# A change to a kernel

A Trainium2 kernel in Tile for eight cores. Each change is traced through the code before it is run; then its result is given, and at the end why.

## The inputs

From the reference program:

~~~python
D_MODEL = 1024
BATCH = 1
SEQ = 2048
DEPTH = 1
GRID_W = 64
CTX_LEN = 256
N_HEADS_A = 8
HEAD_DIM_A = 128
WIDTH_A = N_HEADS_A * HEAD_DIM_A
QKV_CONV = 3
CHUNK = 64
WIDTH_B = 1024
N_GROUPS_B = 8
CONV_B = 3
N_DIR = 2
SPLIT_SIZES = (3 * WIDTH_A, WIDTH_A, 2 * N_DIR * N_HEADS_A, WIDTH_B, WIDTH_B, WIDTH_B, WIDTH_B, D_MODEL, D_MODEL)
IN_COLS = sum(SPLIT_SIZES)
DN_ALPHA = (2.0 * DEPTH) ** 0.25
DN_BETA = (8.0 * DEPTH) ** -0.25
LN_EPS = 1e-5
RMS_EPS = 1e-6
L2_EPS = 1e-6
kernel_name = "hybrid_gdn_shortconv_dit_block"
_first_inputs = setup_float32
~~~

The reference program's inputs, by name, type and shape, before any split over the cores:

~~~text
x: bfloat16 [1, 2048, 1024]
c: bfloat16 [1, 1024]
ctx: bfloat16 [1, 256, 1024]
c_ctx: bfloat16 [1024]
w_mod: bfloat16 [1, 1024, 3072]
b_mod: bfloat16 [1, 3072]
w_in: bfloat16 [1, 1024, 10272]
b_in: bfloat16 [1, 10272]
conv_qkv_w: bfloat16 [1, 3, 3072]
a_log: bfloat16 [1, 2, 8]
dt_bias: bfloat16 [1, 2, 8]
o_norm_w: bfloat16 [1, 128]
conv_b_w: bfloat16 [1, 3, 1024]
conv_b_b: bfloat16 [1, 1024]
w_a: bfloat16 [1, 1024, 1024]
w_b: bfloat16 [1, 1024, 1024]
w_out: bfloat16 [1, 1024, 1024]
ln_g: bfloat16 [1, 1024]
ln_b: bfloat16 [1, 1024]
~~~

## The kernel

This version passes the check below. Parts that the changes do not touch are left out, as marked.

~~~python
import math
import concourse.bass as bass
import concourse.tile as tile
from concourse import mybir
BF = mybir.dt.bfloat16
F32 = mybir.dt.float32
ACTF = mybir.ActivationFunctionType
ALU = mybir.AluOpType
GROUP = [list(range(8))]
LN_EPS = 1e-5
RMS_EPS = 1e-6
L2_EPS = 1e-6
ALPHA = 2.0 ** 0.25
def input_shard_spec():
    return {"w_mod": (None, None, ("core_a", "core_b", "hbm"))}
def kernel(tc, ins, outs):
    nc = tc.nc
    out = outs[0]
    x, c, ctx, c_ctx = ins["x"], ins["c"], ins["ctx"], ins["c_ctx"]
    w_mod, b_mod, w_in, b_in = ins["w_mod"], ins["b_mod"], ins["w_in"], ins["b_in"]
    conv_qkv_w, a_log, dt_bias = ins["conv_qkv_w"], ins["a_log"], ins["dt_bias"]
    o_norm_w, conv_b_w, conv_b_b = ins["o_norm_w"], ins["conv_b_w"], ins["conv_b_b"]
    w_a, w_b, w_out, ln_g, ln_b = ins["w_a"], ins["w_b"], ins["w_out"], ins["ln_g"], ins["ln_b"]
    V, A, P, G, SY = nc.vector, nc.scalar, nc.tensor, nc.gpsimd, nc.sync
# ... lines 25 to 27 left out
    NOSYNC = mybir.DependencyInfo(mybir.DependencyClass.NoSync, mybir.DependencyReason.DATA)
    es = ExitStack()
    with es:
        const = es.enter_context(tc.sbuf_pool(name="const", bufs=1))
        big = es.enter_context(tc.sbuf_pool(name="big", bufs=1))
        wst = es.enter_context(tc.sbuf_pool(name="wst", bufs=4))
        tmp = es.enter_context(tc.sbuf_pool(name="tmp", bufs=2))
        psB = es.enter_context(tc.psum_pool(name="psB", bufs=2))
        psG = es.enter_context(tc.psum_pool(name="psG", bufs=2))
        psR = es.enter_context(tc.psum_pool(name="psR", bufs=2))
# ... lines 38 to 40 left out
        def next_phase(name):
            i = A.preload_act_table_set(name)
            for q in phases[-1]:
                tc.add_manual_dep(i.ins, q.name, NOSYNC, reason="act table order")
            phases.append([i.ins])
        def ph(i):
            tc.add_manual_dep(i.ins, phases[-1][0].name, NOSYNC, reason="act table order")
            phases[-1].append(i.ins)
            return i
        LNEXP, SILU = "natural_log_exp_and_others", "silu_and_others"
        next_phase(LNEXP)
        esM = ExitStack()
        pm = esM.enter_context(tc.sbuf_pool(name="pm", bufs=1, side="right"))
        esA = ExitStack()
        pa = esA.enter_context(tc.sbuf_pool(name="pa", bufs=1))
        prm0 = const.tile([32, 128], BF, name="prm0")
        prm = const.tile([128, 128], BF, name="prm")
        onesb = const.tile([128, 128], BF, name="onesb")
        ident = const.tile([128, 128], BF, name="ident")
# ... lines 60 to 62 left out
        xo = pa.tile([128, 2, 1024], BF, name="xo")
        co = pa.tile([32, 1024], BF, name="co")
        wm = wst.tile([128, 8, 384], BF, name="wm", tag="wB")
        wA = pa.tile([128, 8, 4, 128], BF, name="wA")
        wab32 = const.tile([128, 8, 32], BF, name="wab32")
        al_b = const.tile([128, 2, 8], BF, name="al_b")
        dt_b = const.tile([128, 2, 8], BF, name="dt_b")
        bab_b = const.tile([128, 4, 8], BF, name="bab_b")
        A.dma_start(out=prm0[0:8, :], in_=c[0, :].rearrange("(r f) -> r f", f=128))
        SY.dma_start(out=xo[:, 0], in_=x[0, ds((pid + (pid // 4) * 8) * 128, 128), :])
        A.dma_start(out=prm0[8:16, :], in_=c_ctx[:].rearrange("(r f) -> r f", f=128))
        SY.dma_start(out=co[:], in_=ctx[0, ds(pid * 32, 32), :])
        A.dma_start(out=prm0[16:19, :], in_=b_mod[0, ds(pid * 384, 384)].rearrange("(r f) -> r f", f=128))
        SY.dma_start(out=wm[:], in_=w_mod[0].rearrange("(k p) n -> p k n", p=128))
        SY.dma_start(out=xo[:, 1], in_=x[0, ds((pid + 4) * 128, 128), :])
        G.dma_start(out=prm[33:81, :], in_=b_in[0, 4128:10272].rearrange("(r f) -> r f", f=128))
        G.dma_start(out=prm[19:23, :], in_=b_in[0, 0:4096].rearrange("(s c) -> s c", c=1024)[:, ds(pid * 128, 128)])
        G.dma_start(out=prm[23:32, :], in_=conv_qkv_w[0].rearrange("i (s c) -> (i s) c", c=1024)[:, ds(pid * 128, 128)])
        G.dma_start(out=prm[32:33, :], in_=o_norm_w[:, :])
        G.dma_start(out=prm[81:105, :], in_=conv_b_w[0].rearrange("i (r f) -> (i r) f", f=128))
        G.dma_start(out=prm[105:113, :], in_=conv_b_b[0, :].rearrange("(r f) -> r f", f=128))
        G.dma_start(out=al_b[:], in_=a_log[0].flatten().partition_broadcast(128).rearrange("p (d h) -> p d h", h=8))
        G.dma_start(out=dt_b[:], in_=dt_bias[0].flatten().partition_broadcast(128).rearrange("p (d h) -> p d h", h=8))
        G.dma_start(out=bab_b[:], in_=b_in[0, 4096:4128].partition_broadcast(128).rearrange("p (j h) -> p j h", h=8))
        segw = lambda s: w_in[0, :, 4128 + s * 1024:4128 + (s + 1) * 1024]
        def wload(src, h, after=None):
            w = wst.tile([128, 8, 512], BF, name="wB", tag="wB")
            if after is not None:
                V.tensor_copy(w[0:1, 0, 0:1], after)
            SY.dma_start(out=w[:], in_=src[:, h * 512:h * 512 + 512].rearrange("(k p) n -> p k n", p=128))
            return w
# ... lines 94 to 97 left out
        ones_ms = const.tile([128, 128], BF, name="ones_ms")
        onesf = const.tile([128, 128], F32, name="onesf")
        ut = const.tile([128, 128], F32, name="ut")
        lt = const.tile([128, 128], F32, name="lt")
        sel = const.tile([128, 3, 128], BF, name="sel")
        masks = const.tile([128, 3, 128], BF, name="masks")
        mbd = const.tile([128, 4, 32], BF, name="mbd")
        E16 = const.tile([128, 16, 32], BF, name="E16")
# ... lines 106 to 112 left out
        R6 = const.tile([128, 12, 128], BF, name="R6")
        G.memset(R6[:], 0.0)
        mneg = const.tile([128, 4, 128], BF, name="mneg")
        zb_ = pa.tile([128, 2, 128], BF, name="zb_")
# ... lines 117 to 119 left out
        s8 = pa.tile([128, 16, 8], BF, name="s8")
        s32 = pa.tile([128, 4, 32], BF, name="s32")
        def same(dst, nb, B):
            G.affine_select(dst[:], onesb[:].rearrange("p (b f) -> p b f", f=B), [[-B, nb], [0, B]], ALU.is_ge, 0.0, base=0, channel_multiplier=1)
            G.affine_select(dst[:], dst[:], [[B, nb], [0, B]], ALU.is_ge, 0.0, base=B - 1, channel_multiplier=-1)
# ... lines 125 to 132 left out
        e1 = pa.tile([128, 32], F32, name="e1")
        V.tensor_reduce(e1[:], ident[:].rearrange("p (b f) -> p f b", f=32), mybir.AxisListType.X, ALU.add)
        V.tensor_copy(E16[:], e1[:].unsqueeze(1).to_broadcast([128, 16, 32]))
        epsln = const.tile([128, 4], F32, name="eps")
# ... lines 137 to 140 left out
        def ln_stats(src, np_, nm):
            st = tmp.tile([128, 2, 6], F32, name="st", tag="st")
            for i in range(2):
                V.bn_stats(st[:np_, i, :], src[:, i * 512:(i + 1) * 512])
            mv = tmp.tile([128, 4], F32, name="mv", tag="mv")
            V.bn_aggr(mv[:np_, 0:2], st[:np_])
            ph(A.activation(mv[:np_, 2:3], mv[:np_, 1:2], ACTF.Ln, bias=epsln[:np_, 0:1]))
            ph(A.activation(mv[:np_, 3:4], mv[:np_, 2:3], ACTF.Exp, scale=-0.5))
            return mv
        nTO = pa.tile([128, 8, 160], BF, name="nTO")
        nTM = pa.tile([128, 8, 128], BF, name="nTM")
        nO = pa.tile([128, 8, 8, 160], BF, name="nO")
        nM = pm.tile([128, 8, 8, 128], BF, name="nM")
        n_sb = pa.tile([128, 3, 1024], BF, name="n_sb")
        def normed(i, src, np_, mv):
            V.tensor_scalar(n_sb[:np_, i, :], src, mv[:np_, 0:1], mv[:np_, 3:4], ALU.subtract, ALU.mult)
            pt = psR.tile([128, 8, 128], BF, name="pt", tag="r")
            for k in range(8):
                P.transpose(pt[:, k, :np_], n_sb[:np_, i, k * 128:(k + 1) * 128], ident[:np_, :np_])
            return pt
        def gather(dst, src, stream):
            with tc.collective(replica_groups=GROUP, shared_outs=[dst[:]], sems=1, stream=stream) as cc:
                (recv,) = cc.sems
                inc = cc.remote_dma_broadcast_einops(dst[:], src[:], remote_sem=recv, repeat="R p k t -> S p R k t")
                cc.wait_inc(recv, inc, acquire=[dst[:]])
        ET = mybir.EngineType
        with tc.manual_schedule(engines={ET.DVE, ET.Activation, ET.PE}):
            mvO = ln_stats(xo[:, 0, :], 128, 0)
            pp = psG.tile([128, 128], BF, name="pp", tag="g")
            P.transpose(pp[:, 0:19], prm0[0:19, :], ident[0:19, 0:19])
            pcm = const.tile([128, 32], F32, name="pcm")
            V.tensor_copy(pcm[:, 0:19], pp[:, 0:19])
            sc_e = const.tile([128, 16], F32, name="sc_e")
# ... lines 174 to 177 left out
            scb = const.tile([128, 8, 2], BF, name="scb")
            V.tensor_mul(scb[:].rearrange("p k j -> p j k"), sc_e[:].rearrange("p (j k) -> p j k", j=2),
                         pcm[:, 0:16].rearrange("p (j k) -> p j k", j=2))
            mps = psG.tile([128, 3, 2], F32, name="mps", tag="g")
# ... lines 182 to 184 left out
            modT = const.tile([128, 3, 2], F32, name="modT")
            modi = V.tensor_add(modT[:], mps[:], pcm[:, 16:19].unsqueeze(2).to_broadcast([128, 3, 2]))
            mod = const.tile([128, 8, 3, 2], F32, name="mod")
# ... lines 188 to 203 left out
        pp = psG.tile([128, 128], BF, name="pp", tag="g")
        P.transpose(pp[:], prm[:], ident[:])
        pc = const.tile([128, 128], F32, name="pc")
        V.tensor_copy(pc[:], pp[:])
        pch = const.tile([128, 80], F32, name="pch")
        V.tensor_scalar(pch[:], pc[:, 33:113], 0.5, None, ALU.mult)
        sc1 = const.tile([128, 8, 2], F32, name="sc1")
        V.tensor_scalar(sc1[:], modf[:, 8:16, :], 1.0, None, ALU.add)
        shb = const.tile([128, 8, 2], BF, name="shb")
        V.tensor_copy(shb[:], modf[:, 0:8, :])
        wab = const.tile([128, 8, 4], BF, name="wab")
        late = lambda i: tc.add_manual_dep(i.ins, modi.ins.name, NOSYNC, reason="startup order")
        late(V.tensor_copy(wab[:].unsqueeze(3), wab32[:].rearrange("p k (j h) -> p k j h", h=8)[:, :, :, ds(pid, 1)]))
        sml = const.tile([128, 8], F32, name="sml")
# ... lines 218 to 222 left out
        def colblocks(src, mov, fn, after=None):
            for h in range(2):
                w = src[h] if isinstance(src, list) else wload(src, h, after)
                for j in range(0, 4, 2):
                    ps = psB.tile([128, 2, 256], F32, name="ps", tag="mm")
                    for jj in range(2):
                        for k in range(8):
                            P.matmul(ps[:, jj], w[:, k, (j + jj) * 128:(j + jj + 1) * 128], mov[:, k, :], start=(k == 0), stop=(k == 7))
                    with tc.high_priority():
                        fn(4 * h + j, ps)
        bia = lambda s, j: pc[:, 33 + s * 8 + j:34 + s * 8 + j]
        biah = lambda s, j: pch[:, s * 8 + j:s * 8 + j + 1]
        zsB = big.tile([128, 8, 256], BF, name="zsB", tag="zsB")
        tg = [big.tile([128, 8, 256], BF, name=f"tg{i}") for i in range(2)]
        wX = pm.tile([128, 8, 4, 128], BF, name="wX")
        wC = pa.tile([128, 8, 3, 128], BF, name="wC")
        wabm = const.tile([128, 2, 8, 4], BF, name="wabm")
# ... lines 240 to 245 left out
        bps = psG.tile([128, 4, 2], F32, name="bps", tag="g")
# ... lines 247 to 249 left out
        biasA = const.tile([128, 4, 2], F32, name="biasA")
        V.tensor_add(biasA[:], bps[:], pc[:, 19:23].unsqueeze(2).to_broadcast([128, 4, 2]))
        babp = psG.tile([128, 2, 4], F32, name="babp", tag="g")
# ... lines 253 to 255 left out
        bab = const.tile([128, 2, 4], F32, name="bab")
        V.tensor_add(bab[:], babp[:], sml[:, 4:8].unsqueeze(1).to_broadcast([128, 2, 4]))
        hB = big.tile([128, 8, 256], BF, name="hB", tag="hB")
# ... lines 259 to 261 left out
        nC = pa.tile([128, 8, 8, 32], BF, name="nC")
        nci = V.tensor_copy(nC[:], nO[:, :, :, 0:32].rearrange("p r k t -> p k r t"))
        tc.add_manual_dep(nci.ins, wxi.ins.name, NOSYNC, reason="startup order")
        abp = psS.tile([128, 18, 4], F32, name="abp", tag="s")
# ... lines 266 to 275 left out
        qkv = big.tile([128, 3, 2304], BF, name="qkv")
        zs = big.tile([128, 2048], BF, name="zs")
        cw = lambda s, i: pc[:, 23 + 3 * i + s:24 + 3 * i + s]
        dgw = pm.tile([128, 3, 3, 128], BF, name="dgw")
# ... lines 280 to 282 left out
        ux = [pm.tile([128, 8, 66], BF, name=f"ux{i}") for i in range(6)]
        uc = [pa.tile([128, 258], BF, name=f"uc{i}") for i in range(3)]
        for t in ux + uc:
            G.memset(t[:], 0.0)
        def conv(s, dst, u, n, pool, tag):
            pv = pool.tile([128, 512], F32, name="pv", tag=tag)
            o = pv[:, 0:n] if n == 256 else pv[:].rearrange("p (r t) -> p r t", t=64)
            for i in range(3):
                mv_ = u[:, i:i + n] if n == 256 else u[:, :, i:i + 64]
                P.matmul(o, dgw[:, s, i], mv_, start=(i == 0), stop=(i == 2))
            ph(A.activation(dst, pv[:, 0:n], ACTF.Silu))
        later = []
        def proj_ctx():
            for s in range(3):
                ps = psG.tile([128, 512], F32, name="ps", tag="g")
                for k in range(8):
                    P.matmul(ps[:, 0:256].rearrange("p (r t) -> p r t", t=32), wC[:, k, s, :], nC[:, k], start=(k == 0), stop=(k == 7))
                A.activation(uc[s][:, 1:257], ps[:, 0:256], ACTF.Identity, bias=biasA[:, s, 1:2])
                later.append((qkv[:, s, 0:256], s, uc[s], 256))
        uxn = [0]
        def act_add(o, i_, b_):
            A.activation(o, i_, ACTF.Identity, bias=b_)
        def dve_add(o, i_, b_):
            V.tensor_scalar(o, i_, b_, None, ALU.add)
        def proj(src, sl0, off, ch0, pool, tag, addb, direct=False):
            for s in range(4):
                ps = pool.tile([128, 512], F32, name="ps", tag=tag)
                for k in range(8):
                    P.matmul(ps[:].rearrange("p (r t) -> p r t", t=128), wX[:, k, s, :], src[:, sl0:sl0 + 4, k, off:off + 128],
                             start=(k == 0), stop=(k == 7))
                if s == 3:
                    zv = zs[:, ch0 * 128:ch0 * 128 + 512]
                    if direct:
                        ph(A.activation(zv, ps[:], ACTF.Silu, bias=biasA[:, 3, 0:1]))
                        continue
                    with tc.high_priority():
                        addb(zv, ps[:], biasA[:, 3, 0:1])
                    later.append((zv, None, None, 512))
                    continue
                u = ux[uxn[0] % 6]
                uxn[0] += 1
                with tc.high_priority() if not direct else ExitStack():
                    addb(u[:, :, 1:65], ps[:].rearrange("p (r t) -> p r t", t=64), biasA[:, s, 0:1])
                later.append((qkv[:, s, 256 + ch0 * 128:256 + ch0 * 128 + 512], s, u, 512))
                if direct:
                    convs(True)
        def dve_conv(sg, dst, u):
            t0 = tmp.tile([128, 8, 64], BF, name="t0", tag="sq")
            V.tensor_scalar(t0[:], u[:, :, 0:64], cw(sg, 0), None, ALU.mult)
            t1 = tmp.tile([128, 8, 64], BF, name="t1", tag="rn")
            V.scalar_tensor_tensor(t1[:], u[:, :, 1:65], cw(sg, 1), t0[:], ALU.mult, ALU.add)
            dv = dst.rearrange("p (r t) -> p r t", t=64)
            V.scalar_tensor_tensor(dv, u[:, :, 2:66], cw(sg, 2), t1[:], ALU.mult, ALU.add)
            ph(A.activation(dst, dst, ACTF.Silu))
        def convs(dve=False):
            for dst, sg, u, n in later:
                if dve:
                    dve_conv(sg, dst, u)
                    continue
                if u is None:
                    ph(A.activation(dst, dst, ACTF.Silu))
                else:
                    conv(sg, dst, u, n, psR, "r")
            later.clear()
        proj_ctx()
        lg_in = const.tile([128, 2, 9, 4], F32, name="lg_in")
# ... lines 349 to 357 left out
        def ct(nm, shape=(128, 72), dt=F32):
            return (const if nm == "sp" else pa).tile(list(shape), dt, name=nm)
        ab_, ee, ss, s2, ac, sp = ct("ab_"), ct("ee"), ct("ss"), ct("s2"), ct("ac"), ct("sp")
# ... lines 361 to 373 left out
        gg = const.tile([128, 9, 4], F32, name="gg")
        for d in range(2):
            V.tensor_scalar(gg[:, :, 2 * d:2 * d + 2], spv[:, 0, :, 2 * d:2 * d + 2], sml[:, d:d + 1], -1.0, ALU.mult, ALU.mult)
        gcp = psS.tile([128, 2, 9, 4], F32, name="gcp", tag="s")
# ... lines 378 to 380 left out
        gc = const.tile([128, 2, 36], F32, name="gc")
        V.tensor_copy(gc[:], gcp[:].rearrange("p a b t -> p a (b t)"))
        nbj = const.tile([128, 36], F32, name="nbj")
        spb = sp[:, 36:72]
        V.scalar_tensor_tensor(nbj[:], gc[:, 0], -1.0, spb, ALU.mult, ALU.subtract)
        prt = const.tile([128, 3, 3, 12], BF, name="prt")
        res = const.tile([128, 3, 12], F32, name="res")
# ... lines 388 to 393 left out
        pt = psS.tile([128, 128], BF, name="ptr", tag="s")
        P.transpose(pt[:108, :], prt[:].rearrange("p g a s -> p (g a s)"), ident[:])
        rw = const.tile([108, 128], BF, name="rw")
        V.tensor_copy(rw[:], pt[:108, :])
        for g in range(3):
            SY.dma_start(out=R6[32 * g:32 * g + 3], in_=rw[36 * g:36 * g + 36, :])
        next_phase(SILU)
        convs()
        for sl0, ch0 in ((0, 0), (4, 12)):
            proj(nO, sl0, 32, ch0, psG, "g", act_add, True)
        next_phase(LNEXP)
        esA.close()
        gb = es.enter_context(tc.sbuf_pool(name="gb", bufs=1, reuse_waits="tile"))
        gd = es.enter_context(tc.sbuf_pool(name="gd", bufs=2, reuse_waits="tile"))
        def l2norm(c0, n, pool, tag):
            for s in (1, 0):
                sl = qkv[:, s, c0:c0 + n]
                sq = tmp.tile([128, 512], BF, name="sq", tag="sq")
                V.tensor_mul(sq[:, :n], sl, sl)
                ps = pool.tile([128, 512], F32, name="ps", tag=tag)
                P.matmul(ps[:, :n], onesb[:], sq[:, :n], start=True, stop=True)
                lg = tmp.tile([128, 512], F32, name="lg", tag="lg", bufs=1)
                ph(A.activation(lg[:, :n], ps[:, :n], ACTF.Ln, bias=epsln[:, 1:2]))
                rn = tmp.tile([128, 512], BF, name="rn", tag="rn")
                if s == 0:
                    ph(A.activation(rn[:, :n], lg[:, :n], ACTF.Exp, scale=-0.5, bias=epsln[:, 3:4]))
                else:
                    ph(A.activation(rn[:, :n], lg[:, :n], ACTF.Exp, scale=-0.5))
                V.tensor_mul(sl, sl, rn[:, :n])
        for c0, n in ((0, 256), (256, 512), (256 + 1536, 512)):
            l2norm(c0, n, psG, "g")
        ex = const.tile([128, 3, 36], F32, name="ex")
        V.tensor_sub(ex[:, 1], gc[:, 1], gc[:, 0])
        V.tensor_sub(ex[:, 1], ex[:, 1], sp[:, 36:72])
        ph(A.activation(ex[:, 1], ex[:, 1], ACTF.Exp))
        ph(A.activation(ex[:, 0], gc[:, 0], ACTF.Exp))
        ph(A.activation(ex[:, 2], gc[:, 1], ACTF.Exp))
        GP = gb.tile([128, 18, 2, 128], BF, name="GP")
        QT = qkv[:, 0, :].rearrange("p (c t) -> p c t", t=128)
        KT = qkv[:, 1, :].rearrange("p (c t) -> p c t", t=128)
        VT = qkv[:, 2, :].rearrange("p (c t) -> p c t", t=128)
        Kt, Vt = KT, VT
        def chunkset(c0):
            ps = psR.tile([128, 2, 2, 128], F32, name="psg", tag="r")
            for i in range(2):
                P.matmul(ps[:, i], KT[:, c0 + i, :], qkv[:, 0:2, (c0 + i) * 128:(c0 + i + 1) * 128], start=True, stop=True)
            A.copy(GP[:, c0:c0 + 2], ps[:])
            pt = psR.tile([128, 2, 2, 128], BF, name="pt2", tag="r")
            for i in range(2):
                P.transpose(pt[:, 0, i, :], KT[:, c0 + i, :], ident[:])
                P.transpose(pt[:, 1, i, :], VT[:, c0 + i, :], ident[:])
            A.copy(qkv[:, 1:3, c0 * 128:(c0 + 2) * 128], pt[:].rearrange("p a i t -> p a (i t)"))
        done = set()
        def need(cs):
            for c0 in cs:
                if c0 not in done:
                    done.add(c0)
                    chunkset(c0)
        OTO = gb.tile([128, 8, 128], BF, name="OTO")
        OTM = gb.tile([128, 8, 128], BF, name="OTM")
        def oslot(ch):
            xc = ch - 2
            if 4 <= xc < 12:
                return OTM[:, xc - 4]
            return OTO[:, xc if xc < 4 else xc - 8]
        seen = set()
        Sf = [None, None]
        Sb = [None, None]
        def chunk_of(b, t):
            if b == 0:
                return t % 2
            return 2 * b + t if t < 2 else 18 - 2 * b + (t - 2)
        SBS = [[0, 1, 2], [3, 4, 5, 6], [7, 8]]
        def pidx(nb, bi, t):
            return (t // 2) * 2 * nb + bi * 2 + t % 2
        def cut(ap, stride, off, dstep, count, n):
            return bass.AP(ap.tensor, ap.offset + off, [list(ap.ap[0]), [dstep - off, 2], [stride, count], [1, n]])
        def lowcut(ap, stride, off, dstep, count, n):
            return bass.AP(ap.tensor, ap.offset, [list(ap.ap[0]), [dstep + off, 2], [stride, count], [1, n]])
        def prep(sb):
            D = {}
            q = sb % 2
            gq = g2 if q else gb
            for bi, b in enumerate(SBS[sb]):
                s0 = 4 * b
                cf, cb = chunk_of(b, 0), chunk_of(b, 2)
                need([cf, cb])
                rows = R6[:, 4 * (b % 3):4 * (b % 3) + 4, :]
                ps = psR.tile([128, 4, 128], F32, name="dif", tag="r")
                if b > 0:
                    P.matmul(ps[:], sel[:, b // 3], rows, start=True, stop=True)
                    EG = gd.tile([128, 4, 128], BF, name="EG", tag="EG")
                    ph(A.activation(EG[:], ps[:], ACTF.Exp))
                    ps = psR.tile([128, 4, 128], F32, name="dif", tag="r")
                P.matmul(ps[:], sel[:, b // 3], rows, start=True, stop=False)
                P.matmul(ps[:], ident[:], mneg[:], start=False, stop=True)
                DB = gd.tile([128, 4, 128], BF, name="DB", tag="DB")
                for t in range(4):
                    ph(A.activation(DB[:, t], ps[:, t], ACTF.Exp, bias=nbj[:, s0 + t:s0 + t + 1]))
                NT = gd.tile([128, 4, 128], BF, name="NT", tag="NT")
                PD = gq.tile([128, 4, 128], BF, name="PD", tag=f"PD{bi}{q}")
                QG = gq.tile([128, 4, 128], BF, name="QG", tag=f"QG{bi}{q}")
                hs = [(slice(0, 2), cf), (slice(2, 4), cb)]
                for h, c0 in hs:
                    V.tensor_mul(NT[:, h], GP[:, c0:c0 + 2, 1], DB[:, h])
                nm = gq.tile([128, 3, 4, 128], BF, name="nm", tag=f"nm{bi}{q}")
                V.tensor_mul(nm[:, 0], NT[:], masks[:, 0, :].unsqueeze(1).to_broadcast([128, 4, 128]))
                for m in (1, 2):
                    G.tensor_mul(nm[:, m], NT[:], masks[:, m, :].unsqueeze(1).to_broadcast([128, 4, 128]))
                if b > 0:
                    for h, c0 in hs:
                        V.tensor_mul(PD[:, h], GP[:, c0:c0 + 2, 0], DB[:, h])
                        V.tensor_mul(QG[:, h], QT[:, c0:c0 + 2], EG[:, h])
                D[bi] = (nm, PD, QG, nm[:, 0], nm[:, 1])
            return D
        D = prep(0)
        fill = tc.high_priority(offset=-200000)
        fill.__enter__()
        proj(nM, 0, 0, 4, psB, "mm", dve_add)
        proj(nM, 4, 0, 8, psB, "mm", dve_add)
        xin_ = big.tile([128, 8, 256], BF, name="xin_", tag="e1")
        def f_x(j, ps):
            for jj in range(2):
                act_add(xin_[:, j + jj], ps[:, jj], bia(0, j + jj))
        colblocks(segw(0), hB, f_x, nTM[0:1, 0, 0:1])
        fill.__exit__(None, None, None)
        next_phase(SILU)
        convs()
        next_phase(LNEXP)
        fill = tc.high_priority(offset=-200000)
        fill.__enter__()
        ub = big.tile([128, 8, 4, 66], BF, name="ub", tag="e2")
        G.memset(ub[:], 0.0)
        cz = big.tile([128, 8, 256], BF, name="cz", tag="cz")
        def f_c(j, ps):
            for jj in range(2):
                q = j + jj
                V.scalar_tensor_tensor(ub[:, q, :, 1:65], ps[:, jj].rearrange("p (r t) -> p r t", t=64), bia(2, q),
                                       xin_[:, q].rearrange("p (r t) -> p r t", t=64), ALU.add, ALU.mult)
            p2 = psB.tile([128, 2, 256], F32, name="ps", tag="mm")
            for jj in range(2):
                q = j + jj
                dgb = tmp.tile([128, 3, 128], BF, name="dgb", tag="dgb")
                G.tensor_mul(dgb[:], ident[:].unsqueeze(1).to_broadcast([128, 3, 128]),
                             pc[:, 81 + q:98 + q:8].unsqueeze(2).to_broadcast([128, 3, 128]))
                for i in range(3):
                    P.matmul(p2[:, jj].rearrange("p (r t) -> p r t", t=64), dgb[:, i], ub[:, q, :, i:i + 64], start=(i == 0), stop=(i == 2))
                act_add(cz[:, q], p2[:, jj], pc[:, 105 + q:106 + q])
        colblocks(segw(2), hB, f_c, nTM[0:1, 0, 0:1])
        yb = cz
        def f_b(j, ps):
            for jj in range(2):
                V.scalar_tensor_tensor(yb[:, j + jj], ps[:, jj], bia(1, j + jj), cz[:, j + jj], ALU.add, ALU.mult)
        colblocks(segw(1), hB, f_b)
        fill.__exit__(None, None, None)
        esM.close()
        esQ = ExitStack()
        g2 = esQ.enter_context(tc.sbuf_pool(name="g2", bufs=1, side="right", reuse_waits="tile"))
        def kstage(sb, D):
            for e in range(2):
                for bi, b in enumerate(SBS[sb]):
                    s0 = 4 * b
                    for h, c0 in ((slice(0, 2), chunk_of(b, 0)), (slice(2, 4), chunk_of(b, 2))):
                        G.tensor_mul(D[bi][3 + e][:, h], Kt[:, c0:c0 + 2],
                                     ex[:, e, s0 + h.start:s0 + h.stop].unsqueeze(2).to_broadcast([128, 2, 128]))
        def xstage(sb, D):
            nb = len(SBS[sb])
            ns = 4 * nb
            def packed_mm(m, rhs, lhs=None):
                ps = psP.tile([128, ns, 32], F32, name="pk", tag="pk")
                for bi in range(nb):
                    for t in range(4):
                        i = pidx(nb, bi, t)
                        P.matmul(ps[:, i, :], D[bi][0][:, m, t, :] if lhs is None else lhs[:, i].rearrange("p a b -> p (a b)"),
                                 rhs[:, i, :], start=True, stop=True)
                return ps
            X = gb.tile([128, ns, 32], BF, name="X", tag="X")
            for it in range(7):
                ps = packed_mm(0, X if it else E16[:, 0:ns])
                if it == 0:
                    V.tensor_add(X[:], ps[:], E16[:, 0:ns])
                else:
                    n = 7 - it
                    a_ = [lowcut(z, 8, 8 - n, 64 * nb, 8 * nb, n) for z in (X[:], ps[:], E16[:])]
                    V.tensor_add(a_[0], a_[1], a_[2])
            XT = gb.tile([128, ns, 32], BF, name="XT", tag="XT")
            V.transpose(XT[:], X[:])
            ps = packed_mm(1, X)
            N2 = gb.tile([128, ns, 32], BF, name="N2", tag="N2")
            A.copy(N2[:], ps[:])
            def expand(src, nm):
                o = gb.tile([128, ns, 4, 32], BF, name=nm, tag=nm)
                V.tensor_mul(o[:], src[:].unsqueeze(2).to_broadcast([128, ns, 4, 32]),
                             mbd[:].unsqueeze(1).to_broadcast([128, ns, 4, 32]))
                return o
            N2b = expand(N2, "NXb")
            F = gb.tile([128, ns, 32], BF, name="F", tag="F")
            for it in range(3):
                ps = packed_mm(0, F if it else XT, N2b)
                if it == 0:
                    V.tensor_add(F[:], ps[:], XT[:])
                else:
                    n = 24 - 8 * it
                    a_ = [cut(z, 32, 32 - n, 64 * nb, 2 * nb, n) for z in (F[:], ps[:], XT[:])]
                    V.tensor_add(a_[0], a_[1], a_[2])
            X32 = gb.tile([128, ns, 32], BF, name="X32", tag="X32")
            V.transpose(X32[:], F[:])
            X32b = expand(X32, "NXb")
            Fb = expand(F, "Fb")
            kstage(sb, D)
            return X32b, Fb
        def tstage(sb, D, X32b, Fb):
            bs = SBS[sb]
            nb = len(bs)
            X32v = X32b[:].rearrange("p i a b -> p i (a b)")
            Fbv = Fb[:].rearrange("p i a b -> p i (a b)")
            N3s, T3s, UWs, QEs, ATs = [], [], [], [], []
            for bi in range(nb):
                nm = D[bi][0]
                ps = psG.tile([128, 4, 128], F32, name="n3p", tag="g")
                for t in range(4):
                    P.matmul(ps[:, t], nm[:, 2, t, :], X32v[:, pidx(nb, bi, t), :], start=True, stop=True)
                N3 = gb.tile([128, 4, 128], BF, name="N3", tag=f"N3{bi}")
                A.copy(N3[:], ps[:])
                N3s.append(N3)
                T3s.append(gb.tile([128, 4, 128], BF, name="T3", tag=f"T3{bi}"))
            for it in range(3):
                n = 128 if it == 0 else 128 - 32 * (it + 1)
                o = 128 - n
                for bi in range(nb):
                    N3, T3 = N3s[bi], T3s[bi]
                    fb0 = Fbv[:, 2 * bi, :]
                    fsrc = bass.AP(fb0.tensor, fb0.offset + o, [list(fb0.ap[0]), [2 * nb * 128 - o, 2], [128, 2], [1, n]])
                    ps = psG.tile([128, 4, 128], F32, name="f3p", tag="g")
                    for t in range(4):
                        cs = slice(o, 128) if t < 2 else slice(0, n)
                        P.matmul(ps[:, t, cs], N3[:, t, :], T3[:, t, cs] if it else Fbv[:, pidx(nb, bi, t), :], start=True, stop=True)
                    V.tensor_add(cut(T3[:], 128, o, 256, 2, n), cut(ps[:], 128, o, 256, 2, n), fsrc)
            for bi in range(nb):
                b, T3, KG = bs[bi], T3s[bi], D[bi][3]
                UW = gb.tile([128, 2, 4, 128], BF, name="UW", tag=f"UW{bi}")
                UWs.append(UW)
                psu = psG.tile([128, 4, 128], F32, name="psw", tag="g")
                for t in range(4):
                    P.matmul(psu[:, t], T3[:, t, :], KG[:, t, :], start=True, stop=True)
                A.copy(UW[:, 1], psu[:])
                psu = psG.tile([128, 4, 128], F32, name="psu", tag="g")
                for t in range(4):
                    P.matmul(psu[:, t], T3[:, t, :], Vt[:, chunk_of(b, t), :], start=True, stop=True)
                A.copy(UW[:, 0], psu[:])
            for bi in range(nb):
                b, UW = bs[bi], UWs[bi]
                nm, PD, QG, KG, KD = D[bi]
                AT = gb.tile([128, 4, 128], BF, name="AT", tag=f"T3{bi}")
                QE = gb.tile([128, 4, 128], BF, name="QE", tag=f"N3{bi}")
                psu = psG.tile([128, 4, 128], F32, name="psk", tag="g")
                for t in range(4) if b else (1, 2):
                    P.matmul(psu[:, t], UW[:, 1, t, :], KD[:, t, :], start=True, stop=True)
                ts_ = slice(0, 4) if b else slice(1, 3)
                A.mul(AT[:, ts_], psu[:, ts_], -1.0)
                if b > 0:
                    psu = psG.tile([128, 4, 128], F32, name="psq", tag="g")
                    for t in range(4):
                        P.matmul(psu[:, t], UW[:, 1, t, :], PD[:, t, :], start=True, stop=True)
                    V.tensor_sub(QE[:], QG[:], psu[:])
                for stp in range(2):
                    for d in range(2):
                        scan(b, stp, d, UW, PD, QE, KD, AT)
        SC = psS.tile([128, 2, 2, 128], F32, name="SC", tag="s")
        def scan(b, stp, d, UW, PD, QE, KD, AT):
# ... lines 664 to 679 left out
            first = Sb[d] is None
            P.matmul(pst, KD[:, t, :], UW[:, 0, t, :], start=True, stop=first)
            if not first:
                P.matmul(pst, AT[:, t, :], Sb[d][:], start=False, stop=True)
            nb = gd.tile([128, 128], BF, name="Sb", tag=f"Sb{d}")
            nf = gd.tile([128, 128], F32, name="Sf", tag=f"Sf{d}")
            if first:
                V.tensor_copy(nf[:], pst)
            else:
                V.scalar_tensor_tensor(nf[:], Sf[d][:], ex[:, 2, s0 + t:s0 + t + 1], pst, ALU.mult, ALU.add)
            A.copy(nb[:], nf[:])
            Sb[d], Sf[d] = nb, nf
        mg = big.tile([128, 2, 8, 128], BF, name="mg", tag="e1")
        def tail(pc_i, OT, za, zb):
            OTf = OT[:].rearrange("p c t -> p (c t)")
            for b, z0 in ((0, za), (1, zb)):
                sl = OTf[:, b * 512:b * 512 + 512]
                sq = tmp.tile([128, 512], BF, name="sq", tag="sq")
                ph(A.square(sq[:], sl))
                ps = psR.tile([128, 512], F32, name="ps", tag="r")
                P.matmul(ps[:], ones_ms[:], sq[:], start=True, stop=True)
                lg = tmp.tile([128, 512], F32, name="lg", tag="lg", bufs=1)
                ph(A.activation(lg[:], ps[:], ACTF.Ln, bias=epsln[:, 2:3]))
                rn = tmp.tile([128, 512], BF, name="rn", tag="rn")
                ph(A.activation(rn[:], lg[:], ACTF.Exp, scale=-0.5))
                t1 = tmp.tile([128, 512], BF, name="yt", tag="ma")
                V.scalar_tensor_tensor(t1[:], sl, pc[:, 32:33], rn[:], ALU.mult, ALU.mult)
                V.tensor_mul(sl, t1[:], zs[:, z0 * 128:z0 * 128 + 512])
            yp = ya[:, pc_i]
            with tc.collective(replica_groups=GROUP, shared_outs=[yp], sems=1, stream=f"y{pc_i}") as cc:
                (recv,) = cc.sems
                inc = cc.remote_dma_broadcast_einops(yp, OT[:], remote_sem=recv, rearrange="R p S t -> S p R t")
                cc.wait_inc(recv, inc, acquire=[yp])
            tk = slice(128 * pc_i, 128 * pc_i + 128)
            for h in range(2):
                ps = psB.tile([128, 4, 128], F32, name="ps", tag="mm")
                for j in range(4):
                    for k in range(8):
                        P.matmul(ps[:, j], wa[h][:, k, j * 128:(j + 1) * 128], yp[:, k, :], start=(k == 0), stop=(k == 7))
                hs = slice(4 * h, 4 * h + 4)
                t0 = tmp.tile([128, 4, 128], BF, name="ma", tag="ma")
                V.scalar_tensor_tensor(t0[:], tg[0][:, hs, tk], 1.0, ps[:], ALU.add, ALU.mult)
                V.tensor_add(mg[:, pc_i, hs], t0[:], mb[:, hs, tk])
            r1 = big.tile([128, 1024], F32, name="r1", tag="hB")
            for hf in range(2):
                ps = psB.tile([128, 512], F32, name="ps", tag="mm")
                for k in range(8):
                    P.matmul(ps[:], mg[:, pc_i, k, :], wo[hf][:, k, :], start=(k == 0), stop=(k == 7))
                hs = slice(hf * 512, hf * 512 + 512)
                V.tensor_mul(r1[:, hs], ps[:], gate[:, hs])
                V.scalar_tensor_tensor(r1[:, hs], xr[:, pc_i, hs], ALPHA, r1[:, hs], ALU.mult, ALU.add)
            mv = ln_stats(r1[:], 128, pc_i)
            o = os_[:, pc_i]
            V.tensor_scalar(o, r1[:], mv[:, 0:1], mv[:, 3:4], ALU.subtract, ALU.mult)
            V.tensor_mul(o, o, lngb[:, 0])
            V.tensor_add(o, o, lngb[:, 1])
            if pc_i == 1:
                with tc.collective(replica_groups=GROUP, shared_outs=[oM[:]], sems=1, stream="oM") as cc:
                    (recv,) = cc.sems
                    inc = cc.remote_dma_broadcast_einops(oM[:], o, remote_sem=recv, repeat="R p c -> S p R c")
                    cc.wait_inc(recv, inc, acquire=[oM[:]])
                for g in range(2):
                    SY.dma_start(out=out[0, 512 + 512 * g:1024 + 512 * g, :].rearrange("(r p) c -> p r c", p=128),
                                 in_=oM[:, 4 * g:4 * g + 4])
        def branch_gates():
            def f_z(j, ps):
                for jj in range(2):
                    ph(A.activation(zsB[:, j + jj], ps[:, jj], ACTF.Silu, bias=bia(3, j + jj)))
            colblocks(segw(3), hB, f_z)
            for i in range(2):
                def f_g(j, ps, i=i):
                    for jj in range(2):
                        ph(A.activation(tg[i][:, j + jj], ps[:, jj], ACTF.Tanh, bias=biah(4 + i, j + jj), scale=0.5))
                colblocks(segw(4 + i), hB, f_g)
            V.tensor_mul(yb[:], yb[:], zsB[:])
            mb = big.tile([128, 8, 256], BF, name="mb", tag="e2")
            def f_wb(j, ps):
                V.scalar_tensor_tensor(mb[:, j:j + 2], tg[1][:, j:j + 2], 1.0, ps[:], ALU.add, ALU.mult)
            colblocks(w_b[0], yb, f_wb)
            gate = big.tile([128, 1024], F32, name="gate", tag="cz")
            gh = const.tile([128, 2, 8], BF, name="gh")
            gf = const.tile([128, 8], F32, name="gf")
# ... lines 762 to 764 left out
            for hf in range(2):
                ps = psB.tile([128, 4, 128], F32, name="ps", tag="mm")
                for i in range(2):
                    dg = tmp.tile([128, 4, 128], BF, name="dg", tag="ma")
# ... lines 769 to 772 left out
            lngb = big.tile([128, 2, 1024], BF, name="lngb", tag="zsB")
# ... lines 774 to 776 left out
            wo = [wload(w_out[0], h) for h in range(2)]
            return mb, gate, lngb, wa, wo
        XF = xstage(0, D)
        tstage(0, D, *XF)
        for c0 in (256 + 512, 256 + 1024):
            l2norm(c0, 512, psR, "r")
        D = prep(1)
        XF = xstage(1, D)
        tstage(1, D, *XF)
        esQ.close()
        g3 = es.enter_context(tc.sbuf_pool(name="g3", bufs=1, side="right", reuse_waits="tile"))
        ya = g3.tile([128, 2, 8, 128], BF, name="ya")
        os_ = g3.tile([128, 2, 1024], BF, name="os_")
        oM = g3.tile([128, 8, 1024], BF, name="oM")
        xr = g3.tile([128, 2, 1024], BF, name="xr")
        SY.dma_start(out=xr[:, 0], in_=x[0, ds((pid + (pid // 4) * 8) * 128, 128), :])
        SY.dma_start(out=xr[:, 1], in_=x[0, ds((pid + 4) * 128, 128), :])
        D = prep(2)
        XF = xstage(2, D)
        next_phase(SILU)
        fill = tc.high_priority(offset=-200000)
        fill.__enter__()
        mb, gate, lngb, wa, wo = branch_gates()
        fill.__exit__(None, None, None)
        next_phase(LNEXP)
        with tc.high_priority(offset=-100000):
            tail(1, OTM, 4, 8)
        tstage(2, D, *XF)
        tail(0, OTO, 0, 12)
        oall = [wst.tile([128, 8, 512], BF, name=f"oall{h}", tag="wB") for h in range(2)]
# ... lines 807 to 816 left out
~~~

## The check

Each version is built for the chip and then run in the instruction-level simulator with its race detector on. The run must end, and the outputs must be finite and agree with the reference within bounds. A version can fail by a data race, a semaphore race, a deadlock, NaN or inf, wrong values, a read of memory that it has not written, or a refusal by the build. The simulator fills memory that was never written with NaN and refuses most reads of bytes that still belong to an earlier tile. Tile gives a tile its slot at its first write; tiles of one tag take their slots in the order in which the code first writes them, while other ready work may be reordered; a deadlock over slots is found when the kernel is built.

## Change 1, to the kernel above

~~~diff
--- before.py
+++ after.py
@@ -151,7 +151,7 @@
         nTM = pa.tile([128, 8, 128], BF, name="nTM")
         nO = pa.tile([128, 8, 8, 160], BF, name="nO")
         nM = pm.tile([128, 8, 8, 128], BF, name="nM")
-        n_sb = pa.tile([128, 3, 1024], BF, name="n_sb")
+        n_sb = big.tile([128, 3, 1024], BF, name="n_sb", tag="ns")
         def normed(i, src, np_, mv):
             V.tensor_scalar(n_sb[:np_, i, :], src, mv[:np_, 0:1], mv[:np_, 3:4], ALU.subtract, ALU.mult)
             pt = psR.tile([128, 8, 128], BF, name="pt", tag="r")
@@ -397,14 +397,52 @@
         V.tensor_copy(rw[:], pt[:108, :])
         for g in range(3):
             SY.dma_start(out=R6[32 * g:32 * g + 3], in_=rw[36 * g:36 * g + 36, :])
+        ex = const.tile([128, 3, 36], F32, name="ex")
+        V.tensor_sub(ex[:, 1], gc[:, 1], gc[:, 0])
+        V.tensor_sub(ex[:, 1], ex[:, 1], sp[:, 36:72])
+        ph(A.activation(ex[:, 1], ex[:, 1], ACTF.Exp))
+        ph(A.activation(ex[:, 0], gc[:, 0], ACTF.Exp))
+        ph(A.activation(ex[:, 2], gc[:, 1], ACTF.Exp))
+        SBS = [[0, 1, 2], [3, 4, 5, 6], [7, 8]]
+        def pidx(nb, bi, t):
+            return (t // 2) * 2 * nb + bi * 2 + t % 2
+        def chunk_of(b, t):
+            if b == 0:
+                return t % 2
+            return 2 * b + t if t < 2 else 18 - 2 * b + (t - 2)
+        def dbeg(sb, alloc):
+            res = []
+            for bi, b in enumerate(SBS[sb]):
+                rows = R6[:, 4 * (b % 3):4 * (b % 3) + 4, :]
+                EG = None
+                if b > 0:
+                    ps = psR.tile([128, 4, 128], F32, name="dif", tag="r")
+                    P.matmul(ps[:], sel[:, b // 3], rows, start=True, stop=True)
+                    EG = alloc("EG", bi)
+                    ph(A.activation(EG, ps[:], ACTF.Exp))
+                ps = psR.tile([128, 4, 128], F32, name="dif", tag="r")
+                P.matmul(ps[:], sel[:, b // 3], rows, start=True, stop=False)
+                P.matmul(ps[:], ident[:], mneg[:], start=False, stop=True)
+                DB = alloc("DB", bi)
+                for t in range(4):
+                    ph(A.activation(DB[:, t], ps[:, t], ACTF.Exp, bias=nbj[:, 4 * b + t:4 * b + t + 1]))
+                res.append((DB, EG))
+            return res
+        de0 = big.tile([128, 6, 4, 128], BF, name="de0", tag="ns")
+        DE0 = dbeg(0, lambda nm, bi: de0[:, 2 * bi + (nm == "EG")])
         next_phase(SILU)
         convs()
         for sl0, ch0 in ((0, 0), (4, 12)):
             proj(nO, sl0, 32, ch0, psG, "g", act_add, True)
+        for sl0, ch0 in ((0, 4), (4, 8)):
+            proj(nM, sl0, 0, ch0, psG, "g", act_add, True)
         next_phase(LNEXP)
         esA.close()
+        esM.close()
         gb = es.enter_context(tc.sbuf_pool(name="gb", bufs=1, reuse_waits="tile"))
         gd = es.enter_context(tc.sbuf_pool(name="gd", bufs=2, reuse_waits="tile"))
+        esQ = ExitStack()
+        g2 = esQ.enter_context(tc.sbuf_pool(name="g2", bufs=1, side="right", reuse_waits="tile"))
         def l2norm(c0, n, pool, tag):
             for s in (1, 0):
                 sl = qkv[:, s, c0:c0 + n]
@@ -422,12 +460,6 @@
                 V.tensor_mul(sl, sl, rn[:, :n])
         for c0, n in ((0, 256), (256, 512), (256 + 1536, 512)):
             l2norm(c0, n, psG, "g")
-        ex = const.tile([128, 3, 36], F32, name="ex")
-        V.tensor_sub(ex[:, 1], gc[:, 1], gc[:, 0])
-        V.tensor_sub(ex[:, 1], ex[:, 1], sp[:, 36:72])
-        ph(A.activation(ex[:, 1], ex[:, 1], ACTF.Exp))
-        ph(A.activation(ex[:, 0], gc[:, 0], ACTF.Exp))
-        ph(A.activation(ex[:, 2], gc[:, 1], ACTF.Exp))
         GP = gb.tile([128, 18, 2, 128], BF, name="GP")
         QT = qkv[:, 0, :].rearrange("p (c t) -> p c t", t=128)
         KT = qkv[:, 1, :].rearrange("p (c t) -> p c t", t=128)
@@ -459,37 +491,20 @@
         seen = set()
         Sf = [None, None]
         Sb = [None, None]
-        def chunk_of(b, t):
-            if b == 0:
-                return t % 2
-            return 2 * b + t if t < 2 else 18 - 2 * b + (t - 2)
-        SBS = [[0, 1, 2], [3, 4, 5, 6], [7, 8]]
-        def pidx(nb, bi, t):
-            return (t // 2) * 2 * nb + bi * 2 + t % 2
         def cut(ap, stride, off, dstep, count, n):
             return bass.AP(ap.tensor, ap.offset + off, [list(ap.ap[0]), [dstep - off, 2], [stride, count], [1, n]])
         def lowcut(ap, stride, off, dstep, count, n):
             return bass.AP(ap.tensor, ap.offset, [list(ap.ap[0]), [dstep + off, 2], [stride, count], [1, n]])
-        def prep(sb):
+        def gdalloc(nm, bi):
+            return gd.tile([128, 4, 128], BF, name=nm, tag=nm)[:]
+        def prep(sb, de):
             D = {}
             q = sb % 2
             gq = g2 if q else gb
             for bi, b in enumerate(SBS[sb]):
-                s0 = 4 * b
                 cf, cb = chunk_of(b, 0), chunk_of(b, 2)
                 need([cf, cb])
-                rows = R6[:, 4 * (b % 3):4 * (b % 3) + 4, :]
-                ps = psR.tile([128, 4, 128], F32, name="dif", tag="r")
-                if b > 0:
-                    P.matmul(ps[:], sel[:, b // 3], rows, start=True, stop=True)
-                    EG = gd.tile([128, 4, 128], BF, name="EG", tag="EG")
-                    ph(A.activation(EG[:], ps[:], ACTF.Exp))
-                    ps = psR.tile([128, 4, 128], F32, name="dif", tag="r")
-                P.matmul(ps[:], sel[:, b // 3], rows, start=True, stop=False)
-                P.matmul(ps[:], ident[:], mneg[:], start=False, stop=True)
-                DB = gd.tile([128, 4, 128], BF, name="DB", tag="DB")
-                for t in range(4):
-                    ph(A.activation(DB[:, t], ps[:, t], ACTF.Exp, bias=nbj[:, s0 + t:s0 + t + 1]))
+                DB, EG = de[bi]
                 NT = gd.tile([128, 4, 128], BF, name="NT", tag="NT")
                 PD = gq.tile([128, 4, 128], BF, name="PD", tag=f"PD{bi}{q}")
                 QG = gq.tile([128, 4, 128], BF, name="QG", tag=f"QG{bi}{q}")
@@ -503,52 +518,9 @@
                 if b > 0:
                     for h, c0 in hs:
                         V.tensor_mul(PD[:, h], GP[:, c0:c0 + 2, 0], DB[:, h])
-                        V.tensor_mul(QG[:, h], QT[:, c0:c0 + 2], EG[:, h])
+                        (G if sb else V).tensor_mul(QG[:, h], QT[:, c0:c0 + 2], EG[:, h])
                 D[bi] = (nm, PD, QG, nm[:, 0], nm[:, 1])
             return D
-        D = prep(0)
-        fill = tc.high_priority(offset=-200000)
-        fill.__enter__()
-        proj(nM, 0, 0, 4, psB, "mm", dve_add)
-        proj(nM, 4, 0, 8, psB, "mm", dve_add)
-        xin_ = big.tile([128, 8, 256], BF, name="xin_", tag="e1")
-        def f_x(j, ps):
-            for jj in range(2):
-                act_add(xin_[:, j + jj], ps[:, jj], bia(0, j + jj))
-        colblocks(segw(0), hB, f_x, nTM[0:1, 0, 0:1])
-        fill.__exit__(None, None, None)
-        next_phase(SILU)
-        convs()
-        next_phase(LNEXP)
-        fill = tc.high_priority(offset=-200000)
-        fill.__enter__()
-        ub = big.tile([128, 8, 4, 66], BF, name="ub", tag="e2")
-        G.memset(ub[:], 0.0)
-        cz = big.tile([128, 8, 256], BF, name="cz", tag="cz")
-        def f_c(j, ps):
-            for jj in range(2):
-                q = j + jj
-                V.scalar_tensor_tensor(ub[:, q, :, 1:65], ps[:, jj].rearrange("p (r t) -> p r t", t=64), bia(2, q),
-                                       xin_[:, q].rearrange("p (r t) -> p r t", t=64), ALU.add, ALU.mult)
-            p2 = psB.tile([128, 2, 256], F32, name="ps", tag="mm")
-            for jj in range(2):
-                q = j + jj
-                dgb = tmp.tile([128, 3, 128], BF, name="dgb", tag="dgb")
-                G.tensor_mul(dgb[:], ident[:].unsqueeze(1).to_broadcast([128, 3, 128]),
-                             pc[:, 81 + q:98 + q:8].unsqueeze(2).to_broadcast([128, 3, 128]))
-                for i in range(3):
-                    P.matmul(p2[:, jj].rearrange("p (r t) -> p r t", t=64), dgb[:, i], ub[:, q, :, i:i + 64], start=(i == 0), stop=(i == 2))
-                act_add(cz[:, q], p2[:, jj], pc[:, 105 + q:106 + q])
-        colblocks(segw(2), hB, f_c, nTM[0:1, 0, 0:1])
-        yb = cz
-        def f_b(j, ps):
-            for jj in range(2):
-                V.scalar_tensor_tensor(yb[:, j + jj], ps[:, jj], bia(1, j + jj), cz[:, j + jj], ALU.add, ALU.mult)
-        colblocks(segw(1), hB, f_b)
-        fill.__exit__(None, None, None)
-        esM.close()
-        esQ = ExitStack()
-        g2 = esQ.enter_context(tc.sbuf_pool(name="g2", bufs=1, side="right", reuse_waits="tile"))
         def kstage(sb, D):
             for e in range(2):
                 for bi, b in enumerate(SBS[sb]):
@@ -683,11 +655,11 @@
                 P.matmul(pst, AT[:, t, :], Sb[d][:], start=False, stop=True)
             nb = gd.tile([128, 128], BF, name="Sb", tag=f"Sb{d}")
             nf = gd.tile([128, 128], F32, name="Sf", tag=f"Sf{d}")
-            if first:
-                V.tensor_copy(nf[:], pst)
-            else:
-                V.scalar_tensor_tensor(nf[:], Sf[d][:], ex[:, 2, s0 + t:s0 + t + 1], pst, ALU.mult, ALU.add)
-            A.copy(nb[:], nf[:])
+            for dst in (nb, nf):
+                if first:
+                    V.tensor_copy(dst[:], pst)
+                else:
+                    V.scalar_tensor_tensor(dst[:], Sf[d][:], ex[:, 2, s0 + t:s0 + t + 1], pst, ALU.mult, ALU.add)
             Sb[d], Sf[d] = nb, nf
         mg = big.tile([128, 2, 8, 128], BF, name="mg", tag="e1")
         def tail(pc_i, OT, za, zb):
@@ -776,13 +748,45 @@
             wa = [wload(w_a[0], h) for h in range(2)]
             wo = [wload(w_out[0], h) for h in range(2)]
             return mb, gate, lngb, wa, wo
-        XF = xstage(0, D)
-        tstage(0, D, *XF)
+        D0 = prep(0, DE0)
         for c0 in (256 + 512, 256 + 1024):
             l2norm(c0, 512, psR, "r")
-        D = prep(1)
-        XF = xstage(1, D)
-        tstage(1, D, *XF)
+        D1 = prep(1, dbeg(1, gdalloc))
+        fill = tc.high_priority(offset=-200000)
+        fill.__enter__()
+        xin_ = big.tile([128, 8, 256], BF, name="xin_", tag="e1")
+        def f_x(j, ps):
+            for jj in range(2):
+                act_add(xin_[:, j + jj], ps[:, jj], bia(0, j + jj))
+        colblocks(segw(0), hB, f_x, nTM[0:1, 0, 0:1])
+        ub = big.tile([128, 8, 4, 66], BF, name="ub", tag="e2")
+        G.memset(ub[:], 0.0)
+        cz = big.tile([128, 8, 256], BF, name="cz", tag="cz")
+        def f_c(j, ps):
+            for jj in range(2):
+                q = j + jj
+                V.scalar_tensor_tensor(ub[:, q, :, 1:65], ps[:, jj].rearrange("p (r t) -> p r t", t=64), bia(2, q),
+                                       xin_[:, q].rearrange("p (r t) -> p r t", t=64), ALU.add, ALU.mult)
+            p2 = psB.tile([128, 2, 256], F32, name="ps", tag="mm")
+            for jj in range(2):
+                q = j + jj
+                dgb = tmp.tile([128, 3, 128], BF, name="dgb", tag="dgb")
+                G.tensor_mul(dgb[:], ident[:].unsqueeze(1).to_broadcast([128, 3, 128]),
+                             pc[:, 81 + q:98 + q:8].unsqueeze(2).to_broadcast([128, 3, 128]))
+                for i in range(3):
+                    P.matmul(p2[:, jj].rearrange("p (r t) -> p r t", t=64), dgb[:, i], ub[:, q, :, i:i + 64], start=(i == 0), stop=(i == 2))
+                act_add(cz[:, q], p2[:, jj], pc[:, 105 + q:106 + q])
+        colblocks(segw(2), hB, f_c, nTM[0:1, 0, 0:1])
+        yb = cz
+        def f_b(j, ps):
+            for jj in range(2):
+                V.scalar_tensor_tensor(yb[:, j + jj], ps[:, jj], bia(1, j + jj), cz[:, j + jj], ALU.add, ALU.mult)
+        colblocks(segw(1), hB, f_b)
+        fill.__exit__(None, None, None)
+        XF = xstage(0, D0)
+        tstage(0, D0, *XF)
+        XF = xstage(1, D1)
+        tstage(1, D1, *XF)
         esQ.close()
         g3 = es.enter_context(tc.sbuf_pool(name="g3", bufs=1, side="right", reuse_waits="tile"))
         ya = g3.tile([128, 2, 8, 128], BF, name="ya")
@@ -791,8 +795,8 @@
         xr = g3.tile([128, 2, 1024], BF, name="xr")
         SY.dma_start(out=xr[:, 0], in_=x[0, ds((pid + (pid // 4) * 8) * 128, 128), :])
         SY.dma_start(out=xr[:, 1], in_=x[0, ds((pid + 4) * 128, 128), :])
-        D = prep(2)
-        XF = xstage(2, D)
+        D2 = prep(2, dbeg(2, gdalloc))
+        XF = xstage(2, D2)
         next_phase(SILU)
         fill = tc.high_priority(offset=-200000)
         fill.__enter__()
@@ -801,7 +805,7 @@
         next_phase(LNEXP)
         with tc.high_priority(offset=-100000):
             tail(1, OTM, 4, 8)
-        tstage(2, D, *XF)
+        tstage(2, D2, *XF)
         tail(0, OTO, 0, 12)
         oall = [wst.tile([128, 8, 512], BF, name=f"oall{h}", tag="wB") for h in range(2)]
         for h in range(2):
~~~

### Trace

1. The hunks in order.
 - `n_sb` moves from `pa` to `big`, tag "ns".
 - `ex`, `SBS`, `pidx` and `chunk_of` move ahead of the first SILU phase. New `dbeg(sb, alloc)` uses psR tag "r" and makes the DB/EG exponentials. `de0` in `big` takes tag "ns" and `DE0` is filled.
 - Two `proj(nM, ...)` calls go direct in psG tag "g". `esM.close()` and the opening of `g2` move earlier.
 - The old `ex` block and the helper copies are removed. `gdalloc` takes tiles from `gd`, tags "DB" and "EG". `prep(sb, de)` reads its DB/EG from a list, and QG goes to GpSimd for sb > 0.
 - The fill blocks move after `prep(1, ...)`. `scan` writes `nb` and `nf` each straight from PSUM. The main sequence becomes D0, D1, fill, xstage/tstage 0 and 1. `D2` is prepared from `dbeg(2, gdalloc)`.

2. Tag "ns": `n_sb` is 3 × 1024 × 2 = 6144 bytes and `de0` is 6 × 4 × 128 × 2 = 6144 bytes, so the slot does not grow. The last readers of `n_sb` are the transposes in `normed`, which do not depend on `de0`. The exponentials that first write `de0` wait for them. Indices are `2 * bi + (nm == "EG")`: bi = 0 gives 0 for DB, bi = 1 gives 2 and 3, bi = 2 gives 4 and 5. Index 1 is never written, since EG is None for b = 0, and `if b > 0:` guards the EG read. Closed.

3. Does `big` still fit? `pa` loses 6144 bytes and `big` gains them, which is neutral while `pa` is open. After `esA.close()` the 6 KiB remains beside gb, gd and the right-side pool. A total is not formed here. It stays a small open risk.

4. Moved `ex`: `gc` is written by `V.tensor_copy(gc[:], gcp[:]...)` and `sp` is a const tile written earlier (`spb = sp[:, 36:72]` is already used by `nbj`). R6 is loaded by the three `SY.dma_start(out=R6[32 * g:32 * g + 3], ...)` just above `dbeg(0)`, and Tile orders the matmul after them. The activations lie in the LNEXP phase, before `next_phase(SILU)`. Closed.

5. `proj(nM, ..., True)` twice: each takes three `ux` tiles and all four direct calls take 12 from a ring of 6. Call 3 reuses `ux0`, whose reader `dve_conv` was issued by `convs(True)` right after each fill, so only a plain write-after-read wait arises. The pads at columns 0 and 65 stay zero because only `1:65` is written. `ch0` = 4 and 8 fill channels 4 to 11, the same range as the removed calls. `later` is empty at the end. `wX`, `dgw`, `ux` and `nM` have no later reader, so `esM.close()` follows their last use. Closed.

6. `scan`: each destination is computed from `pst`, one PSUM tensor input, with `Sf[d]` in SBUF and a [P,1] scalar. The Trainium skill on PSUM allows VectorE one PSUM tensor input, which this keeps. `Sb[d], Sf[d] = nb, nf` follows the loop, so both copies read the old `Sf`. The bf16 result is one rounding of the same fp32 expression. The early lines of `scan` are left out, but the state update is visible. Closed.

7. QG on GpSimd: `QG`, `QT` and `EG` are all SBUF, so the PSUM ban on GpSimd is not met. Closed.

8. `prep(1, dbeg(1, gdalloc))`: Python evaluates the argument first, so all of `dbeg(1)` is traced before any instruction of `prep(1)`. `SBS[1]` is `[3, 4, 5, 6]`, so there are four DB tiles and four EG tiles. `gd` has `bufs=2`, and `gdalloc` gives no other count. Can DB for b = 5 get a slot?
 - DB3 takes slot 0 and DB4 takes slot 1.
 - DB5's first write needs DB3 or DB4 released, which needs every reader of that tile finished.
 - Those readers are `V.tensor_mul(NT[:, h], GP[:, c0:c0 + 2, 1], DB[:, h])` and the PD multiply, in `prep(1)` for b = 3 or b = 4.

9. A later reader is harmless if it can become ready by itself, since ready work may be reordered. What does it need? For b = 3, `cf` = 6 and `cb` = 18 − 6 = 12. `D0` covers b = 0 (chunk 0), b = 1 (2 and 16) and b = 2 (4 and 14), so `done` = {0, 2, 16, 4, 14}. Hence 6 and 12 are new, and `need([6, 12])` calls `chunkset(6)`, whose `A.copy(GP[:, c0:c0 + 2], ps[:])` writes the GP operand.

10. `chunkset(6)` takes `ps = psR.tile(..., tag="r")`. Tag "r" has two slots, and tiles of one tag are first written in code order. The order is: dif EG3, dif DB3, dif EG4, dif DB4, dif EG5, dif DB5, dif EG6, dif DB6, then `psg` of chunk 6. `psg` takes its turn after dif DB6. dif DB6 needs the slot of dif DB5, or a free slot beside it. dif DB5 is released only after the four exponentials into DB5. If dif EG6 clears the other slot, dif DB6 can take it, but its exponential needs DB6, which comes after DB5 in tag "DB". Both psR slots are then held by dif DB5 and dif DB6, and `psg` has none.

11. The cycle closes: DB5's exponential waits for the slot of DB3 or DB4; DB3 waits for the NT multiply; NT waits for GP[6:8]; GP waits for `psg`; `psg` waits for the psR slots of dif DB5 and dif DB6; dif DB5 waits for DB5's exponential; DB4 waits for the NT multiply of b = 4, whose GP needs a `psg` still later in tag "r". No engine order enters it, so no reordering of ready work opens it. EG alone might pass, because its reader needs only `QT`, which `l2norm` has already produced.

12. The removed form interleaved per block: DB, then NT and PD before the next DB, with `need` ahead of the dif tiles. That kept two slots enough. `dbeg(0)` escapes through `de0`, which has separate room for three blocks. `dbeg(2)` has only b = 7 and 8, two DB and two EG, which fit. The fault is in sb = 1 only.

13. The moved fill: its `wload` calls read `nTM[0:1, 0, 0:1]` after `esA.close()`, when `gb` may cover `pa`. This would come after the cycle, and how closed pools hold a tile is builder behaviour not shown. It is left open and ranks lower.

14. Ranking: the slot cycle of steps 8 to 11 is certain on every schedule and is found when the kernel is built. The space growth in step 3 and the `nTM` read in step 13 are only possible. The forecast is a deadlock over the DB tag of `gd` and tag "r" of psR.

Verdict before the run: it deadlocks (chance of passing: 4 in 100).

### Result

The version deadlocked.

~~~text
concourse.bass_interp.DeadlockException: Deadlock detected!
Tile dg_3147 (needed by I-3148, InstTensorTensor from kernel.py::741) is waiting for a slot of tag 'ma' of pool 'tmp' (bufs=2); all of that tag's slots are held by dg_3139, dg_3142.
Tile DB_1206 (needed by I-1207, InstActivation from kernel.py::428) is waiting for a slot of tag 'DB' (without tag= or offset=, a tile's tag is its name) of pool 'gd' (bufs=2); all of that tag's slots are held by DB_1182, DB_1194.
Tile psg_1223 (needed by I-1224, InstMatmult from kernel.py::471) is waiting for a slot of tag 'r' of pool 'psR' (bufs=2); all of that tag's slots are held by dif_1203, dif_1215.
Tile ps_2856 (needed by I-2857, InstMatmult from kernel.py::230) is waiting for a slot of tag 'mm' of pool 'psB' (bufs=2); all of that tag's slots are held by ps_2816, ps_2835.
Tile wB_3014 (needed by I-3015, InstDMACopy from kernel.py::92) is waiting for a slot of tag 'wB' (without tag= or offset=, a tile's tag is its name) of pool 'wst' (bufs=4); all of that tag's slots are held by wB_2854, wB_2894, wB_2934, wB_2974.
If the tiles on a line above must be live at the same time, raise bufs= for their tag or give some of them another tag.
Core 0, ins I-1208, InstActivation from kernel.py::428 deadlocked waiting for instruction I-1207, InstActivation from kernel.py::428 to start in instruction I-1208
Core 0, ins I-1209, InstActivation from kernel.py::428 deadlocked waiting for instruction I-1207, InstActivation from kernel.py::428 to start in instruction I-1209
Core 0, ins I-1221, InstActivation from kernel.py::428 deadlocked waiting 
~~~

## Trying a fix

Steps 8 to 11 found this: DB_1206 is the third DB tile with DB_1182 and DB_1194 unreleased, and psg_1223 lacks the "r" slots held by dif_1203 and dif_1215. Yielding each block inside prep restores interleaving without more space; the ma, mm and wB lines are likely downstream.

~~~diff
--- before.py
+++ after.py
@@ -412,5 +412,4 @@
             return 2 * b + t if t < 2 else 18 - 2 * b + (t - 2)
         def dbeg(sb, alloc):
-            res = []
             for bi, b in enumerate(SBS[sb]):
                 rows = R6[:, 4 * (b % 3):4 * (b % 3) + 4, :]
@@ -427,8 +426,7 @@
                 for t in range(4):
                     ph(A.activation(DB[:, t], ps[:, t], ACTF.Exp, bias=nbj[:, 4 * b + t:4 * b + t + 1]))
-                res.append((DB, EG))
-            return res
+                yield DB, EG
         de0 = big.tile([128, 6, 4, 128], BF, name="de0", tag="ns")
-        DE0 = dbeg(0, lambda nm, bi: de0[:, 2 * bi + (nm == "EG")])
+        DE0 = list(dbeg(0, lambda nm, bi: de0[:, 2 * bi + (nm == "EG")]))
         next_phase(SILU)
         convs()
@@ -500,4 +498,5 @@
         def prep(sb, de):
             D = {}
+            de = iter(de)
             q = sb % 2
             gq = g2 if q else gb
@@ -505,5 +504,5 @@
                 cf, cb = chunk_of(b, 0), chunk_of(b, 2)
                 need([cf, cb])
-                DB, EG = de[bi]
+                DB, EG = next(de)
                 NT = gd.tile([128, 4, 128], BF, name="NT", tag="NT")
                 PD = gq.tile([128, 4, 128], BF, name="PD", tag=f"PD{bi}{q}")
~~~

For sb = 1 and 2, need, the exponentials and their readers are again written block by block, so two DB, EG and "r" slots suffice. The list around dbeg(0) keeps DE0 ahead of the SILU phase. No tile or byte is added. What remains is whatever the first fault hid: 6144 bytes moved into big, the earlier g2, or the nTM read after esA.close(), which the passing version also had. Chance of passing: 82 in 100.

The patched version passed the check.

The patched version passed the check and was not run on a chip. The patch cures the fault for the check: each block's `need` and readers are written before the next block's DB. It gives up writing all exponentials of sb = 1 ahead of `prep(1)`, and those of sb = 2 ahead of `prep(2)`; the early `DE0` stays. Four slots for "DB" and "EG" in `gdalloc` are another place, at a space cost that no run tested.

## Why change 1 failed

The rule that decides the case is the given one that tiles of one tag are first written in code order, which here put a tile that the first block's readers need behind tiles that wait for those readers. Before the change, `prep` wrote each block's `need`, exponentials and multiplies before the next block's, so two slots were enough.

On a chip. The build stops while the instructions are being ordered, so no program exists and nothing reaches a chip.

The trace in hindsight. The forecast was right, and steps 8 to 11 decided it. Step 10's condition that dif EG6 clears is met: `dif_1215` holds a slot, and no EG tile is listed as waiting.

One detail is false, in step 13: "its `wload` calls read `nTM[0:1, 0, 0:1]`". `colblocks(segw(1), hB, f_b)` passes no `after`, so only the loads for `segw(0)` and `segw(2)` read it.

The patched version keeps the `n_sb` move and those `nTM` reads after `esA.close()`, so the doubts of steps 3 and 13 are closed for the check. Step 3 formed no total, and step 6 left the early lines of `scan` unread.

To carry over. When a loop that filled and consumed a rotating tile per trip is split into fill-all then consume-all, compare the trip count with `bufs`, and check whether the first consumer needs a later tile of a tag that the waiting fills hold.
